# A change to a kernel

A Trainium2 kernel in raw Bass. Each change is traced through the code before it is run; then its result is given, and at the end why.

## The inputs

From the reference program:

~~~python
D_MODEL = 1024
BATCH = 1
SEQ = 1024
DEPTH = 1
DEC_BATCH = 8
DEC_SEQ = 1
PAST_LEN = 1024
PAGE_SIZE = 128
HEAD_DIM = 64
A_HEADS = 8
A_KV_HEADS = 4
A_GROUP = A_HEADS // A_KV_HEADS
D_ATTN = A_HEADS * HEAD_DIM
IDX_HEADS = 8
IDX_DIM = 64
TOPK_MAX = 256
Q_BLOCK = 128
N_BUCKETS = 32
MAX_DISTANCE = 128
H_HEADS = 8
H_KEY = 64
H_VAL = 64
D_HKEY = H_HEADS * H_KEY
D_HGRN = H_HEADS * H_VAL
HG_CHUNK = 64
D_MIX = D_ATTN + D_HGRN
EPS = 1e-6
SPLIT_WIDTHS = (D_ATTN, A_KV_HEADS * HEAD_DIM, A_KV_HEADS * HEAD_DIM, D_ATTN,
                IDX_HEADS * IDX_DIM, IDX_HEADS, IDX_DIM,
                D_HKEY, D_HKEY, D_HGRN, D_HGRN)
D_IN = sum(SPLIT_WIDTHS)
kernel_name = 'hymba_dsa_hgrn2_step'
F32 = jnp.float32
_drawn_inputs = setup_inputs
def setup_inputs(seed: int = 0) -> dict:
    key = jax.random.key(seed)
    ks = jax.random.split(key, 16)
    n_pages = PAST_LEN // PAGE_SIZE
    n_pool = (DEC_BATCH * n_pages * 5) // 4
    nrm = jax.random.normal
    page_table = jax.random.permutation(ks[0], n_pool)[:DEC_BATCH * n_pages]
    page_table = page_table.reshape(DEC_BATCH, n_pages).astype(jnp.int32)
    return {
        'x_prompt': nrm(ks[1], (BATCH, SEQ, D_MODEL), F32),
        'x_sample': nrm(ks[2], (DEC_BATCH, DEC_SEQ, D_MODEL), F32),
        'cache_k': nrm(ks[3], (DEPTH, n_pool, PAGE_SIZE, A_KV_HEADS, HEAD_DIM), F32),
        'cache_v': nrm(ks[4], (DEPTH, n_pool, PAGE_SIZE, A_KV_HEADS, HEAD_DIM), F32),
        'cache_ik': nrm(ks[5], (DEPTH, n_pool, PAGE_SIZE, IDX_DIM), F32),
        'state_hgrn': 0.5 * nrm(ks[6], (DEPTH, DEC_BATCH, H_HEADS, H_KEY, H_VAL), F32),
        'page_table': page_table,
        'rel_bias': 0.5 * nrm(ks[7], (N_BUCKETS, A_HEADS), F32),
        'ln_g': 1.0 + 0.1 * nrm(ks[8], (DEPTH, D_MODEL), F32),
        'w_in': nrm(ks[9], (DEPTH, D_MODEL, D_IN), F32) * D_MODEL ** -0.5,
        'q_norm_g': 1.0 + 0.1 * nrm(ks[10], (DEPTH, HEAD_DIM), F32),
        'k_norm_g': 1.0 + 0.1 * nrm(ks[11], (DEPTH, HEAD_DIM), F32),
        'hgrn_lb': nrm(ks[12], (DEPTH + 1, D_HKEY), F32),
        'hgrn_norm_g': 1.0 + 0.1 * nrm(ks[13], (DEPTH, H_VAL), F32),
        'w_out': nrm(ks[14], (DEPTH, D_MIX, D_MODEL), F32) * D_MIX ** -0.5,
    }
def setup_inputs(seed=0):
    import zlib
    import numpy as np
    out = dict(_drawn_inputs(seed))
    spreads = {}
    factors = {'rel_bias': 3.125, 'q_norm_g': 8.0}
    for name, (base, spread) in spreads.items():
        noise = np.random.default_rng([zlib.crc32(name.encode()), seed]).standard_normal(out[name].shape)
        drawn = base * np.exp(spread * noise) if base else spread * noise
        out[name] = __import__('jax').numpy.asarray(drawn.astype(out[name].dtype))
    for name, factor in factors.items():
        out[name] = (out[name] * factor).astype(out[name].dtype)
    return out
~~~

## The kernel

This version passes the check below. Parts that the changes do not touch are left out, as marked.

~~~python
import numpy as np
import concourse.bass as bass
from concourse import mybir
from contextlib import ExitStack
F32 = mybir.dt.float32
F32R = mybir.dt.float32r
BF16 = mybir.dt.bfloat16
F16 = mybir.dt.float16
I32 = mybir.dt.int32
ACT = mybir.ActivationFunctionType
ALU = mybir.AluOpType
AX = mybir.AxisListType
P = 128
# ... lines 14 to 17 left out
SB = 8
TT = T + SB
PAST = 1024
NPG = PAST // P
NPOOL = 80
HD = 64
AH, KVH, IH, HH = 8, 4, 8, 8
# ... lines 25 to 31 left out
UW = 256
NEAR = 2 * P
CONSTS_IN = 14 * 16
UL = 383
ROUNDS = 31
BR = SB * AH
NCAND = 8
SHIFTS = [28, 25, 23, 20, 17, 14, 11, 8, 5, 2, 0]
AGAIN = {1: 0, 9: 1}
SROUNDS = len(SHIFTS)
# ... lines 42 to 45 left out
         ("hg", 1), ("k", 0), ("q", 0), ("hg", 2), ("q", 1), ("gh", 1),
         ("hg", 3), ("v", 0), ("ga", 0), ("ga", 1)]
NU = len(UNITS)
LATE = 6
# ... lines 50 to 56 stand in the diff
VALUES_AT = [SOFT_AT + x for x in (6, 8, 10, 10, 12, 14, 16, 16)]
SHARED_FROM = SOFT_AT
ORDER = [7, 6, 5, 4, 3, NT, 2, 1, 0]
MIX_AT = [35, 37, 39, 42, 45, 48, 53, 59]
# ... lines 61 to 63 left out
def width(u):
    return XW if u == UIX else UW
# ... lines 66 to 119 left out
for _lag, _kind in ((2, "out"), (0, "intra"), (1, "keys")):
# ... lines 121 to 123 left out
SC0 = {t: sum(P * (x + 1) for x in range(2, t)) for t in range(2, NT)}
SCW = sum(P * (x + 1) for x in range(2, NT))
def hymba_step(nc, x_prompt, x_sample, w_main, w_ix, cache_kt, cache_v, cache_ikt, state, pages,
# ... lines 127 to 129 left out
    with ExitStack() as ctx:
# ... lines 131 to 149 left out
        def ge(eng, s, v):
            if v > 0:
                eng.wait_ge(s, v)
# ... lines 153 to 176 left out
        HIT = sb("bit_kept", [7], I32)
# ... lines 178 to 184 left out
        E8H = sb("head_select", [BR])
# ... lines 186 to 189 left out
        CBI = sb("candidate_bits", [SROUNDS + 1], I32)
        SAME = sb("same_row", [BR], BF16)
        KEEP = sb("bits_to_keep", [2], I32)
        FLG = sb("enough", [1], BF16)
# ... lines 194 to 200 left out
        UT = sb("bias_by_distance", [UL])
# ... lines 202 to 204 left out
        QS, KA, KB, _ = over(XR0, ("qT_stack", [AH, TT], F32R), ("kT_high", [KVH, TT], F32R),
                             ("kT_low", [KVH, TT], F32R))
        WR = sb("w_raw", [2, 4, UW])
        W0 = cur[0]
        VP = [over(W0 + o, (f"page_values_{x}", [NPG, UW], F32))[0]
              for x, o in enumerate((-8192, 0, 16384, 8192, 24576))]
        WH = sb("w_high", [2, KC, UW], F32R)
        WL = sb("w_low", [2, KC, UW], F32R)
# ... lines 213 to 217 left out
        SCS = sb("scores_sample", [PAST + 32])
# ... lines 219 to 226 left out
        QR, KR, _ = over(S0 + SCW * 2, ("q_rows", [2, 512], F32), ("k_rows", [2, KVH, 2, HD], F32))
        SQ, _ = over(S0 + SCW * 2, ("square", [512], F32))
        XRS, YST, _ = over(S0 + SCW * 4, ("x_res", [2, UW], F32), ("y_rows", [2, UW], F32))
        MSKS, _e = over(S0 + SCW * 4, ("mask_sample", [PAST + 16], BF16))
        assert _e <= R0_, (_e, R0_)
        PTP, _e = over(S0 + SCW * 4, ("prob_T", [NPG, BR], F32))
        assert _e <= R0_, (_e, R0_)
        FB, QB, _ = over(R0_, ("decay_log", [T], F32), ("hq", [T], F32))
        PSM, _ = over(cur[0], ("prob_sample", [PAST + 4], F32))
        JK0 = cur[0]
        JK = sb("flag", [PAST + 8], F16)
        CU = sb("flag_count", [PAST + 8], F16)
        QRS, KRS, _e = over(JK0, ("q_rows_sample", [512], F32), ("k_rows_sample", [KVH, 2, HD], F32))
        assert _e <= cur[0]
        IKT2, _ = over(S0 + SCW * 4, ("index_keys_T2", [PAST], F32))
        JA, _ = over(JK0, ("square_junk", [D], BF16))
        AGR, _ = over(JK0, ("agate_in", [2, 512], F32))
# ... lines 244 to 247 left out
        WR1, = over(I0, ("w_raw_1", [2, 4, UW], F32))[:1]
# ... lines 249 to 253 left out
        QD, _ = over(_e - NT * P * 4, ("q_decayed_ref", [T], F32))
        assert _e <= cur[0], (_e, cur[0])
        OSM, _ = over(I0, ("out_by_head", [SB, UW], F32))
        AO, PB, _e = over(I0, ("attn_out", [NT + 1, 512], F32), ("prob", [3, T], F32))
        KP = [over(o, (f"page_keys_{x}", [2, 512], F32))[0]
              for x, o in enumerate((W0 - 8192, W0 - 4096, W0, W0 + 4096, S0 + SCW * 2, S0 + SCW * 2 + 4096))]
        QPD, JKS, CUS, _ = over(I0, ("q_padded", [2, SB, 32], F32), ("flag_sample", [PAST + 8], F16),
                                ("flag_count_sample", [PAST + 8], F16))
        assert _e <= cur[0]
        TRF, ANT, _ = over(cur[0], ("causal_add_f", [P], F32), ("antidiagonal", [P], F32))
        VN, PN, DG, _e = over(cur[0] - 2048, ("v_new", [UW], F32), ("prob_new", [BR], F32), ("diag", [BR], F32))
# ... lines 265 to 272 left out
        ST_OFF = cur[0]
# ... lines 274 to 279 left out
        IQP, _ = over(ST_OFF + 2048, ("iq_padded", [4, BR], F32))
        RSM, _e = over(H0, ("relu_sample", [PAST + 1], F32))
# ... lines 282 to 288 left out
        def ps(bank, n=512, r=P, r0=0, o=0):
            return PSA[r0:r, bank * 512 + o:bank * 512 + o + n]
# ... lines 291 to 312 left out
        OH, REL, _ = over(ST_OFF, ("bucket_of_distance", [UL], F32), ("rel_bias", [AH], F32))
# ... lines 314 to 322 left out
        SIDE = {-1: [("products", 0)], 0: [("new_key", 0)], HGRN_AT: [("hgrn", 0)],
# ... lines 324 to 350 left out
        def inverse_root(eng, link, out, x, tmp, done=None):
# ... lines 352 to 493 left out
        def sp_tail(sp, numbers):
            def load_mix(x):
                i = ORDER[x]
                ge(sp, s["mix_transposed"], 2 * (x - 1))
                ge(sp, s["mix_attn_ready"], x - 1)
# ... lines 499 to 501 left out
            def y_part(y, a, b):
                v, x = OUTS[y]
                i = ORDER[x]
                c = slice(v * UW, (v + 1) * UW)
                return a[0, i * P:(i + 1) * P, c] if i < NT else b[:, 0, c]
            def load_res(y):
                ge(sp, s["y_ready"], y - 1)
# ... lines 509 to 522 left out
            sp.dma_start(VN[0:SB, :], v_sample[:, :, 0].rearrange("a b h d -> (a b) (h d)")).then_inc(s["new_values_in"], 16)
# ... lines 524 to 542 left out
            sp.wait_ge(s["sample_out_copied"], SB // 2)
            for kv in range(KVH):
                sp.dma_start(d_ao.rearrange("b (k g d) -> k g b d", g=2, d=HD)[kv],
                             OSM[2 * kv:2 * kv + 2, :, kv * HD:(kv + 1) * HD]).then_inc(s["sample_attn_out"], 16)
            load_mix(2)
            sp.wait_ge(s["sample_attn_out"], 16 * KVH)
# ... lines 549 to 577 left out
        def gp_tail(gp, link, numbers):
# ... lines 579 to 623 left out
            gp.memset(QPD[:, :, :, :], 0.0).then_inc(s["sample_q_cleared"], 1)
# ... lines 625 to 656 left out
        def q_parts(i):
            c = slice(i * P, (i + 1) * P)
            lo, hi = ps(3, 512, HD).rearrange("p (j t) -> p j t", t=P), ps(3, 512, P, HD).rearrange("p (j t) -> p j t", t=P)
            return c, lo, hi
        def act_query_tile(act, i):
            c, lo, hi = q_parts(i)
            act.wait_ge(s["q_rows_transposed"], i + 1)
            act.activation(QS[0:HD, 0:AH:2, c], lo, ACT.Copy)
            act.activation(QS[HD:P, 1:AH:2, c], hi, ACT.Copy).then_inc(s["q_high_ready"], 1)
        def act_sample_queries(act):
            act.wait_ge(s["sample_q_transposed"], 1)
            act.wait_ge(s["sample_q_cleared"], 1)
            for kv2 in range(2):
                for g in range(2):
                    dst = bass.AP(QPD, kv2 * HD * 512 + 2 * kv2 + g, [[512, HD], [256 + 4, 2], [4 * 32, 2], [32 + 8, 4]])
                    src = ps(6, 32, (g + 1) * HD, g * HD)\
                        .rearrange("p (c k a b) -> p c k a b", c=2, k=2, a=2)[:, :, kv2]
                    last = act.activation(dst, src, ACT.Copy)
            last.then_inc(s["sample_q_ready"], 1)
        def act_bias(act):
            act.wait_ge(s["bias_in"], 16)
            act.wait_ge(s["intra_products_ready"], NT * NG)
            act.activation(BH[:, :, :], BRAW[:, :, :], ACT.Copy).then_inc(s["bias_high_ready"], 1)
        def mix_high(act, x):
            i = ORDER[x]
            for h in (1, 0):
# ... lines 683 to 689 left out
                act.activation(XH[:, 4 * h:4 * h + 4, row0(i):row0(i) + rows(i)], src, ACT.Copy)\
                    .then_inc(s["mix_high_ready"], 1)
        def act_tail(act, link, high_w):
            def sample(kind, b):
                if kind == "hgrn":
                    act.wait_ge(s["sample_hgrn_ready"], 1)
                    act.activation(ps(6, HD, BR, o=320), ps(6, HD, BR, o=256), ACT.Square, accum_out=MN[0:BR, 0:1])
# ... lines 697 to 706 stand in the diff
                                   bias=SMS[0:BR, 1:2], accum_out=SMS[0:BR, 2:3]).then_inc(s["sample_exp_ready"], 1)
                elif kind == "weights":
                    high_w(NU + b)
                elif kind == "mix":
                    mix_high(act, b)
            for side in SIDE[-1]:
                sample(*side)
            act.wait_ge(s["ho_out"], 16 * NG)
            for m in range(NA + 1):
                if m < NA:
# ... lines 717 to 719 left out
                    ge(act, s["probs_transposed"], m - 2)
# ... lines 721 to 723 left out
                if m1 >= 0 and not by_dve(m1):
                    w = P * (tile(m1) + 1)
                    act.wait_ge(s["probs_transposed"], m1 + 1)
                    ge(act, s["attn_values_done"], (m1 - 1) // 2)
# ... lines 728 to 732 left out
                    act.activation(PTS[m1 % 3][:, :, :].rearrange("p b t -> p (b t)")[:, 0:w], ps(4, w), ACT.Copy)\
                        .then_inc(s["probs_T_act_ready"], 1)
                for side in SIDE.get(m1, ()) if m1 >= 0 else ():
                    sample(*side)
# ... lines 737 to 747 left out
        def dve_norm(dve, link, chain, i):
# ... lines 749 to 756 left out
            dve.tensor_tensor(KR[:, sl, :, 1, :], k, rep(KG[:, :], KVH), ALU.mult)
            dve.tensor_tensor(k, k, rep(KG[:, :], KVH), ALU.mult).then_inc(s["qk_normed"], 1)
        def dve_norm_sample(dve, link):
# ... lines 760 to 763 left out
            link(dve.tensor_tensor(k, k, bc(SQK[0:SB, 1, NT, AH:12], HD), ALU.mult))
            dve.tensor_tensor(q, q, rep(QG[0:SB, :], AH), ALU.mult)
            dve.tensor_tensor(k, k, rep(KG[0:SB, :], KVH), ALU.mult).then_inc(s["sample_qk_ready"], 1)
        def sample_sign(dve, link):
# ... lines 768 to 773 stand in the diff
            link(dve.tensor_scalar(JKS[HD:P, 0:PAST + 1], SCS[HD:P, 0:PAST + 1], CAND[HD:P, 6:7].bitcast(F32), None,
                                   ALU.is_ge, ALU.add, accum_out=CNT[HD:P, 6:7]))
# ... lines 776 to 782 stand in the diff
                                       ALU.bitwise_or, ALU.bitwise_and))
            else:
                link(dve.tensor_scalar(U[HD:P, 6:7], U[HD:P, 6:7], HIT[HD:P, 6:7], None, ALU.bitwise_or))
        def dve_build(dve, i):
# ... lines 787 to 814 left out
        def dve_tail(dve, link):
# ... lines 816 to 828 left out
            def mix_low(x):
                i = ORDER[x]
                c = slice(row0(i), row0(i) + rows(i))
# ... lines 832 to 837 left out
            def add_residual(y):
# ... lines 839 to 841 left out
                ge(dve, s[f"y_out{y % 2}"], 16 * (y // 2))
                dve.tensor_tensor(YST[0:r, y % 2, :], ps(OBANK[y], UW, r), XRS[0:r, y % 2, :], ALU.add)\
                    .then_inc(s["y_ready"], 1)
            def sample(kind, b):
# ... lines 846 to 858 left out
                elif kind == "round":
                    if b > 0:
                        sample_keep(dve, link, b - 1)
                    if b < SROUNDS:
                        sample_try(dve, link, b)
                elif kind == "sample_mask":
                    r = slice(HD, HD + SB)
                    flag, total = JKS[r, 0:PAST + 1], CUS[r, 0:PAST + 1]
                    sc, thr = SCS[r, 0:PAST + 1], CAND[r, 6:7].bitcast(F32)
# ... lines 868 to 877 left out
                    else:
                        link(dve.scalar_tensor_tensor(flag, sc, thr, total, ALU.is_gt, ALU.add))
                        dve.tensor_scalar(MSKS[0:SB, 0:PAST + 1], flag, -1.0, -NEG, ALU.add, ALU.mult).then_inc(s["masks_ready"], 1)
                elif kind == "logits":
# ... lines 882 to 888 stand in the diff
                        dve.wait_ge(s["sample_half_copied"], 2)
                        c = slice(b * 512, (b + 1) * 512)
                        dve.tensor_tensor(PSM[0:BR, c], PSM[0:BR, c], ps(6, 512, BR), ALU.add).then_inc(s["sample_half_masked"], 1)
                    else:
                        dve.wait_ge(s["sample_half_masked"], 2)
                        dve.wait_ge(s["new_key_score_ready"], 1)
                        link(dve.tensor_tensor(PSM[0:BR, PAST:PAST + 1], SMS[0:BR, 3:4], ps(6, 1, BR), ALU.add))
                        link(dve.reduce_max(SMS[0:BR, 0:1], PSM[0:BR, 0:PAST + 1], axis=AX.X))
                        dve.tensor_scalar(SMS[0:BR, 1:2], SMS[0:BR, 0:1], -HD ** -0.5, None, ALU.mult)\
                            .then_inc(s["sample_max_ready"], 1)
                elif kind == "probs_T":
                    dve.wait_ge(s["sample_probs_transposed"], 1)
                    dve.tensor_copy(PTP[:, :, :].rearrange("p g n -> p (g n)"), ps(6)).then_inc(s["sample_probs_T_ready"], 1)
                    dve.tensor_scalar(DG[0:BR, :], IDN[0:BR, 0:BR], PSM[0:BR, PAST:PAST + 1], None, ALU.mult)\
                        .then_inc(s["new_prob_diag_ready"], 1)
                elif kind == "prob_new":
                    dve.wait_ge(s["sample_spread"], 5)
                    dve.tensor_copy(PN[0:SB, :], ps(6, BR, SB)).then_inc(s["new_prob_ready"], 1)
# ... lines 907 to 914 left out
            for side in SIDE[-1]:
                sample(*side)
            for m in range(NA + 3):
                if m - 3 == SOFT_AT:
                    dve.wait_ge(s["sample_exp_ready"], 1)
                    link(dve.reciprocal(SMS[0:BR, 3:4], SMS[0:BR, 2:3]))
                    dve.tensor_scalar(PSM[0:BR, 0:PAST + 1], PSM[0:BR, 0:PAST + 1], SMS[0:BR, 3:4], None, ALU.mult)\
# ... lines 922 to 937 left out
                if 0 <= m1 < NA and by_dve(m1):
                    w = P * (tile(m1) + 1)
                    dve.wait_ge(s["probs_transposed"], m1 + 1)
                    ge(dve, s["attn_values_done"], (m1 - 1) // 2)
                    dve.tensor_copy(PTS[m1 % 3][:, :, :].rearrange("p b t -> p (b t)")[:, 0:w], ps(4, w))\
                        .then_inc(s["probs_T_dve_ready"], 1)
                for side in SIDE.get(m1, ()) if m1 >= 0 else ():
                    sample(*side)
# ... lines 946 to 951 left out
        def pe_build(pe, i):
# ... lines 953 to 955 left out
            ge(pe, s["k_built"], i)
            for j in range(KVH):
                last = pe.transpose(ps(2, P, o=j * P), KR[:, i % 2, j, :, :].rearrange("p a d -> p (a d)"), IDN[:, :])
            last.then_inc(s["k_rows_transposed"], 1)
            ge(pe, s["q_built"], i)
# ... lines 961 to 969 left out
        def pe_tail(pe):
            def scores(m):
# ... lines 972 to 979 left out
                ge(pe, s["probs_ready"], m - 1)
# ... lines 981 to 1004 left out
            def values(p):
                t, kv = tile(2 * p), p % KVH
                evacuated(2 * p)
                evacuated(2 * p + 1)
                if p == 0:
                    pe.wait_ge(s["values_in"], 16)
                    pe.wait_ge(s["intra_copied"], NT * NG)
# ... lines 1012 to 1017 stand in the diff
                                         PTS[(2 * p + g) % 3][:, b, :], start=b == 0, stop=b == t)
                last.then_inc(s["attn_values_done"], 1)
            def mix(x):
                i = ORDER[x]
# ... lines 1022 to 1024 left out
                if x == 0:
                    pe.wait_ge(s["sample_out_copied"], SB // 2)
                for h in range(2):
                    ge(pe, s["mix_low_ready"], 2 * x)
# ... lines 1029 to 1033 left out
            def out(y):
# ... lines 1035 to 1043 left out
                for k in range(KC):
                    for a, ww in ((XH, WH), (XL, WH), (XH, WL)):
                        last = pe.matmul(ps(OBANK[y], UW, rows(i)), a[:, k, row0(i):row0(i) + rows(i)], ww[:, sl, k, :],
                                         start=k == 0 and a is XH and ww is WH, stop=k == KC - 1 and ww is WL)
                last.then_inc(s["out_done"], 1)
            def sample(kind, b):
                if kind == "new_key":
                    pe.wait_ge(s["new_key_products_ready"], 1)
                    pe.wait_ge(s["intra_copied"], NT * NG)
                    pe.matmul(ps(7, AH, BR), E8[0:8, :], SN[0:SB, :], start=True, stop=True)
                    pe.matmul(ps(7, 1, BR, o=8), E8H[0:8, :], UT[0:8, 2 * P - 1:2 * P], start=True, stop=True)\
# ... lines 1055 to 1061 stand in the diff
                    if b == 0:
# ... lines 1063 to 1079 stand in the diff
                        pe.wait_ge(s["masks_ready"], 7)
                        pe.wait_ge(s["sample_hgrn_copied"], 1)
                    else:
                        pe.wait_ge(s["sample_half_masked"], b)
# ... lines 1084 to 1086 left out
                elif kind == "probs_T":
                    pe.wait_ge(s["sample_probs_ready"], 1)
                    for g in range(NPG):
                        last = pe.transpose(ps(6, BR, o=g * BR), PSM[0:BR, g * P:(g + 1) * P], IDN[0:BR, 0:BR])
# ... lines 1091 to 1095 left out
                elif kind == "hgrn":
                    pe.wait_ge(s["sample_half_copied"], 2)
# ... lines 1098 to 1103 left out
                elif kind == "values":
                    pair, half = b // 2, b % 2
                    if half == 0:
                        for x in (2 * pair, 2 * pair + 1):
                            pe.wait_ge(s[f"pages_in{x % 6}"], KEY_PAGES[x % 6] + 128 * (x // 6 + 1))
                        ge(pe, s["sample_out_copied"], pair)
# ... lines 1110 to 1124 stand in the diff
                elif kind == "out":
                    out(b)
            for side in SIDE[-1]:
                sample(*side)
            scores(0)
            for m in range(NA):
                if m + 1 < NA:
# ... lines 1132 to 1140 stand in the diff
                        sample(*side)
            values(NA // 2 - 1)
            for y in range(IN_LOOP, len(OUTS)):
                out(y)
# ... lines 1145 to 1147 left out
        def _(sp):
# ... lines 1149 to 1161 left out
            for dst, src in ((PT_[0:1, :], pages), (LBR[:, :, :], lbs), (BITF[:, :], c_bits),
                             (QG[:, :], q_g), (KG[:, :], k_g), (HNG[:, :], hn_g),
                             (E8[0:8, :], c_e8[0]), (E8H[0:8, :], c_e8[1]), (OH[0:32, :], c_oh), (REL[0:32, :], rel),
# ... lines 1165 to 1174 left out
            sp.dma_start(d_ut.ap(), UT[0:AH, :]).then_inc(s["bias_table_out"], 16)
            load_weights(sp, 4)
            staged = 0
            for u in range(3, NU):
# ... lines 1179 to 1185 left out
                for q, (v, form, i, c) in enumerate(jobs(u)):
# ... lines 1187 to 1195 left out
                    if kind in STAGED:
                        ge(sp, s["job_copied"], n + 1)
                        dst = {"gh": d_gh, "ga": d_ga, "q": d_q, "k": d_k}.get(kind)
# ... lines 1199 to 1201 left out
                        else:
                            dst = dst[row0(i):row0(i) + rows(i), a * UW:(a + 1) * UW]
                        sp.dma_start(dst, STG[0:rows(i), staged % 4, :]).then_inc(s[f"rows_out{staged % 4}"], 16)
                        staged += 1
                if kind == "hv":
                    ge(sp, s["job_copied"], JOB0[u + 1])
                    for hh in range(2):
                        src = HV[0:SB, NT, a * UW:(a + 1) * UW].rearrange("b (j h v) -> b h j v", h=2, v=HD)
                        sp.dma_start(d_hv.ap()[hh, :, 2 * a:2 * a + 2, :], src[:, hh]).then_inc(s["hv_out"], 16)
                if u - 3 in HGU[:NG - 1]:
                    j = HGU.index(u - 3)
                    ge(sp, s["chunk_output_copied"], NT * (j + 1))
# ... lines 1214 to 1217 left out
        def _(gp):
            chain = [0]
            def link(ins):
                chain[0] += 1
                ins.then_inc(s["gp_chain"], 1)
                gp.wait_ge(s["gp_chain"], chain[0])
            gp.memset(IQP[:, :, :], 0.0).then_inc(s["init_gp"], 1)
# ... lines 1225 to 1227 left out
            def prep(j):
                if j < NG - 1:
                    gp.wait_ge(s["decay_sums_ready"], j + 1)
                    ge(gp, s["chunk_output_ready"], NT * j)
                    ge(gp, s["state_updated"], NT * j)
                    ge(gp, s["ho_out"], 16 * j)
                    exponents(gp)
                gp.wait_ge(s["exponentials_ready"], 3 * j + 1)
                for x in range(4):
                    t = slice(x * 2 * P, (x + 1) * 2 * P)
# ... lines 1238 to 1244 left out
                for x in range(4):
                    t = slice(x * 2 * P, (x + 1) * 2 * P)
# ... lines 1247 to 1260 left out
            def load_index_keys(bp):
                if bp == 3:
                    gp.wait_ge(s["x_transposed"], 2 * KC)
                for g in range(NPG):
                    ge(gp, s[f"index_pages_in{bp}"], 16 * g)
                    dst = IKT2[:, g * P:(g + 1) * P] if bp == 3 else IKT[:, bp, g * P:(g + 1) * P]
                    col = bp * NPG + g
                    gp.indirect_dma_start(dst, None, cache_ikt.rearrange("a d k -> (a d) k"),
                                          bass.IndirectOffsetOnAxis(ap=PGX[:, col:col + 1], axis=0))\
                        .then_inc(s[f"index_pages_in{bp}"], 16)
            gp.wait_ge(s["init_gp"], 3)
            gp.iota(CBI[:, SROUNDS:SROUNDS + 1], [[0, 1]], base=0, channel_multiplier=1).then_inc(s["init_gp"], 1)
# ... lines 1273 to 1290 left out
            for u in range(2, NU):
# ... lines 1292 to 1313 left out
                for n in range(JOB0[u], JOB0[u + 1]):
                    for event in EVENTS.get(n, ()):
# ... lines 1316 to 1322 left out
        def _(act):
            chain = [0]
            def link(ins):
                chain[0] += 1
                ins.then_inc(s["act_chain"], 1)
                act.wait_ge(s["act_chain"], chain[0])
            def squares(i):
                r = rows(i)
                act.wait_ge(s[f"x_in{i}"], 16)
                ge(act, s["x_squares_ready"], i)
                act.activation(JA[0:r, :], x_buf(i)[0:r], ACT.Square,
                               accum_out=STAT[0:r, 0, i:i + 1]).then_inc(s["x_squares_ready"], 1)
            def scale_rows(i):
                act.wait_ge(s["x_roots_ready"], i // 3 + 1)
                act.activation(x_buf(i), x_buf(i), ACT.Copy, scale=STAT[:, 3, i:i + 1]).then_inc(s["x_rows_scaled_act"], 1)
            def high_x(c, ks):
                t0, cw = CHUNKS[c]
                for k in ks:
                    act.wait_ge(s["x_transposed"], KC * c + k + 1)
                    act.activation(XH[:, k, t0:t0 + cw], ps(x_bank(c, k), cw), ACT.Copy, scale=LG[:, k:k + 1])\
                        .then_inc(s["x_high_ready"], 1)
            def high_w(u):
# ... lines 1345 to 1351 left out
                elif u == NU + 1:
                    act.wait_ge(s["sample_values_done"], SB)
                    act.wait_ge(s["sample_attn_out"], 16 * KVH)
                elif u > NU + 1:
                    act.wait_ge(s["out_done"], OEND[u - NU - 2])
                for h in range(2):
# ... lines 1358 to 1361 left out
                    act.activation(WH[:, u % 2, 4 * h:4 * h + 4, 0:w], raw(u)[:, h, :, 0:w], ACT.Copy)\
                        .then_inc(s["weights_high_ready"], 1)
            def prep_log(j):
                act.wait_ge(s["job_copied"], JOB0[HGU[j] + 1])
                c = slice(j, j + 1)
# ... lines 1367 to 1380 left out
            def prep_heads(j):
                act.wait_ge(s["q_decayed_ready"], j + 1)
                for hh in range(2):
                    r = slice(hh * HD, hh * HD + HD)
                    last = act.activation(QT[r, hh, :], QD[r, :], ACT.Copy)
                last.then_inc(s["q_by_head_ready"], 1)
            def chunk(kind, j, c):
                n = NT * j + c
                if kind == "intra":
                    act.wait_ge(s["intra_products_ready"], n + 1)
                    ge(act, s["chunk_output_ready"], n - 1)
                    src = ps(6 + n % 2, 256).rearrange("p (i h t) -> p i h t", h=2, t=SUB)
                    for i in range(NSUB):
                        w = SUB * (i + 1)
                        act.activation(ATB[0:w, n % 2, :, i * SUB:(i + 1) * SUB], src[0:w, i], ACT.Copy)
                    act.activation(KTN[:, n % 2, :], ps(6 + n % 2, P, o=256), ACT.Copy).then_inc(s["intra_copied"], 1)
                elif kind == "keys":
                    act.wait_ge(s["state_part_ready"], n + 1)
                    ge(act, s["state_updated"], n - 1)
                    for hh in range(2):
                        r, o = slice(hh * HD, (hh + 1) * HD), hh * HD
                        last = act.activation(TMP[r, n % 2, o:o + HD], ps(5, HD, o + HD, o, o), ACT.Copy,
                                              scale=DE[r, 1, c:c + 1])
                    last.then_inc(s["state_part_decayed"], 1)
                else:
                    act.wait_ge(s["chunk_output_ready"], n + 1)
                    if c == 0:
                        ge(act, s["ho_out"], 16 * j)
# ... lines 1409 to 1413 left out
                    act.activation(HO[:, c, :], ps(4, P), ACT.Copy, scale=HD ** -0.5).then_inc(s["chunk_output_copied"], 1)
            staged = [0]
            def evac(unit, q):
# ... lines 1417 to 1422 left out
                if kind == "iq":
# ... lines 1424 to 1426 left out
                    dst = slice(t0 + lo - 2 * P, t0 + hi - 2 * P)
                    act.activation(IQS[0:HD, 2 * j, dst], ps(bank, hi - lo, HD, o=lo), ACT.Copy)
                    last = act.activation(IQS[HD:P, 2 * j + 1, dst], ps(bank, hi - lo, P, HD, lo), ACT.Copy)
                    if c == 2:
                        act.wait_ge(s["init_gp"], 1)
                        iqp = IQP[:, :, :].rearrange("p a b -> p (a b)")
                        for hh in range(2):
                            for b2 in range(2):
                                last = act.activation(
                                    iqp[b2 * HD:(b2 + 1) * HD, 8 * b2 + 2 * j + hh:4 * BR:BR + 16],
                                    ps(bank, SB, (hh + 1) * HD, hh * HD, 256)[:, b2:SB:2], ACT.Copy)
                elif kind == "ix":
                    t0, cw = CHUNKS[c]
                    hi = min(T - t0, cw)
                    act.activation(IXT[0:XW, t0:t0 + cw], ps(bank, cw, XW), ACT.Copy)
                    act.activation(IA[0:HD, t0:t0 + hi], ps(bank, hi, HD), ACT.Copy)
                    last = act.activation(IB[HD:P, t0:t0 + hi], ps(bank, hi, HD), ACT.Copy)
# ... lines 1444 to 1454 left out
                elif kind == "hv":
                    last = act.activation(HV[0:r, i, a * UW:(a + 1) * UW], ps(bank, UW, r), ACT.Copy)
                elif kind in STAGED:
                    g = staged[0]
                    ge(act, s[f"rows_out{g % 4}"], 16 * (g // 4))
                    last = act.activation(STG[0:r, g % 4, :], ps(bank, UW, r),
                                          ACT.Silu if kind in ("gh", "ga") else ACT.Copy)
                    if kind in ("q", "k"):
                        h0 = AH if kind == "k" else a * 4
                        for h in range(4):
                            last = act.activation(ps(bank, HD, r, o=UW + h * HD), ps(bank, HD, r, o=h * HD), ACT.Square,
# ... lines 1466 to 1468 left out
            def index_rows():
                act.wait_ge(s["job_copied"], IX_JOBS)
                act.activation(IKNEW[0:HD, :], IXT[0:HD, T:TT:2], ACT.Copy)
                act.activation(IKNEW[HD:P, :], IXT[0:HD, T + 1:TT:2], ACT.Copy).then_inc(s["new_index_keys_ready"], 1)
                for g, (lo, hi) in enumerate(((0, 5), (5, NT), (NT, NT + 1))):
# ... lines 1474 to 1477 left out
                    act.activation(IW[0:r, lo:hi, :], src[:, :, HD:XW], ACT.Copy, scale=float(IH ** -0.5 * HD ** -0.5))
                    act.activation(IKN[0:r, lo:hi, :], src[:, :, 0:HD], ACT.Copy).then_inc(s["index_rows_copied"], 1)
                act.wait_ge(s["bias_table_ready"], 1)
                act.activation(UT[0:AH, :], ps(4, UL, AH), ACT.Copy, scale=8.0).then_inc(s["bias_table_copied"], 1)
            def index_relu(m):
# ... lines 1483 to 1485 left out
                ge(act, s["index_scores_added"], m - 1)
                act.activation(RB[:, m % 2, 0:w], ps(4 + 2 * (m % 2), w), ACT.Relu).then_inc(s["index_relu_ready"], 1)
            def lower_bounds():
# ... lines 1489 to 1491 left out
                link(act.activation(NOML[:, :], OML[:, :], ACT.Copy, scale=-1.0))
# ... lines 1493 to 1504 left out
            for u in (0, *range(2, NU)):
# ... lines 1506 to 1509 left out
                for q in range(len(jobs(u))):
# ... lines 1511 to 1528 left out
                    if n == KEYS_ROWS_AT:
                        index_rows()
                    for m in ITEMS_AT.get(n, ()):
                        index_relu(m)
# ... lines 1533 to 1539 stand in the diff
                        j = HGU.index(u - 1)
                        if q == EXP_AT[j][0]:
                            prep_exp(j, 0)
                        if q == EXP_AT[j][1]:
# ... lines 1544 to 1548 left out
                    for event in EVENTS.get(n, ()):
# ... lines 1550 to 1560 left out
        def _(dve):
            chain = [0]
            def link(ins):
                chain[0] += 1
                ins.then_inc(s["dve_chain"], 1)
                dve.wait_ge(s["dve_chain"], chain[0])
# ... lines 1567 to 1572 left out
            def x_roots(g):
                c = slice(3 * g, 3 * g + 3)
# ... lines 1575 to 1596 left out
            def constants():
# ... lines 1598 to 1600 left out
                number = CBI[:, SROUNDS:SROUNDS + 1]
                for x, r in ((0, 2), (1, SROUNDS - 1)):
                    dve.memset(KEEP[:, x:x + 1], -2 ** (SHIFTS[r] + 3))
                link(dve.tensor_scalar(number, number, 56, None, ALU.bitwise_and))
                for r in range(SROUNDS):
                    dve.tensor_scalar(CBI[:, r:r + 1], number, float(SB), 2.0 ** (SHIFTS[r] - 3), ALU.max, ALU.mult)
                dve.tensor_tensor(OML[:, :], LBR[:, 0, :], LBR[:, 1, :], ALU.subtract).then_inc(s["init_dve"], 1)
            def low_index(n, u, i, c):
# ... lines 1609 to 1614 left out
                else:
                    lo, hi = max(2 * P - t0, 0), min(T - t0, cw)
                    j = 2 * UNITS[u][1] + i
                    dst = slice(t0 + lo - 2 * P, t0 + hi - 2 * P)
# ... lines 1619 to 1634 left out
            def index_weights():
# ... lines 1636 to 1640 left out
                link(dve.tensor_copy(SAME[HD:P, :], ps(5, BR, P, HD)))
                dve.memset(SAME[HD:HD + SB, :], 0.0)
# ... lines 1643 to 1645 left out
            def sample_scores():
                dve.wait_ge(s["sample_index_summed"], 1)
                dve.tensor_copy(SCS[HD:P, 0:PAST + 1], ps(4, PAST + 1, P, HD)).then_inc(s["sample_index_ready"], 1)
# ... lines 1649 to 1659 left out
            def rounds(a, b):
                start = chain[0]
                with dve.Fori(a, b) as it:
# ... lines 1663 to 1667 left out
                    dve.tensor_scalar(HIT[:, 0:6], CNT[:, 0:6], float(TOPK), BITF[:, bass.ds(it, 1)],
                                      ALU.is_ge, ALU.mult).then_inc(s["dve_chain"], 1)
                    dve.wait_ge(s["dve_chain"], done + 8)
                    dve.tensor_tensor(U[:, 0:6], U[:, 0:6], HIT[:, 0:6], ALU.bitwise_or).then_inc(s["dve_chain"], 1)
# ... lines 1672 to 1693 left out
            for u in (0, 2, 3):
                for q, (v, form, i, c) in enumerate(jobs(u)):
# ... lines 1696 to 1708 left out
                    for m in ITEMS_AT.get(n, ()):
# ... lines 1710 to 1738 left out
        def _(pe):
# ... lines 1740 to 1752 left out
            def chunk(kind, j, c):
# ... lines 1754 to 1756 left out
                if kind == "intra":
# ... lines 1758 to 1760 left out
                    ge(pe, s["intra_copied"], n - 1)
# ... lines 1762 to 1769 left out
                elif kind == "keys":
                    pe.wait_ge(s["intra_copied"], n + 1)
                    ge(pe, s["state_part_decayed"], n)
                    pe.matmul(ps(5, P), KTN[:, n % 2, :], v, start=True, stop=True).then_inc(s["state_part_ready"], 1)
                else:
                    ge(pe, s["state_updated"], n)
                    ge(pe, s["chunk_output_copied"], n)
# ... lines 1777 to 1786 left out
            def index_item(m):
# ... lines 1788 to 1795 left out
                ge(pe, s["index_relu_ready"], m - 1)
# ... lines 1797 to 1802 left out
            def index_rows():
# ... lines 1804 to 1812 left out
                pe.matmul(ps(5, BR, P, HD), E8H[0:8, :], E8H[0:8, :], start=True, stop=True).then_inc(s["bias_table_ready"], 1)
            def sample_index():
                pe.wait_ge(s["index_relu_ready"], len(ITEMS))
                pe.wait_ge(s["const_in"], CONSTS_IN)
                pe.wait_ge(s["new_index_keys_ready"], 1)
                for bp in range(4):
# ... lines 1819 to 1825 stand in the diff
                pe.wait_ge(s["sample_index_relu"], 1)
                pe.wait_ge(s["index_weights_selected"], 1)
                for c, w in ((0, 512), (1, 512), (2, 1)):
                    last = pe.matmul(ps(4 + c, w, P, HD), WSEL[0:BR, :], RSM[0:BR, c * 512:c * 512 + w], start=True, stop=True)
                last.then_inc(s["sample_index_summed"], 1)
            def unit(group):
                begun = set()
                for q, (u, form, i, c) in enumerate(jobs(group)):
# ... lines 1834 to 1845 left out
                    items = ITEMS_AT.get(n - 1, ())
# ... lines 1847 to 1873 left out
                    for event in EVENTS.get(n, ()):
# ... lines 1875 to 1883 left out
_OUTS = [(1, T, D), (SB, 1, D), (1, 1, T, KVH, HD), (1, 1, T, KVH, HD), (1, 1, T, HD), (1, 1, HH, HD, HD),
         (1, SB, 1, KVH, HD), (1, SB, 1, KVH, HD), (1, SB, 1, HD), (1, SB, HH, HD, HD)]
def _columns():
# ... lines 1887 to 1889 left out
    for kind, a in UNITS:
# ... lines 1891 to 1894 left out
        else:
            out.append([(part[kind] + a * UW, UW)])
# ... lines 1897 to 1926 left out
def kernel(**inputs):
# ... lines 1928 to 1936 left out
    main += [unit_layout(w_out[:, c * UW:(c + 1) * UW]) for c in range(NUO)]
    data = {
# ... lines 1939 to 1941 left out
        "cache_v": x["cache_v"][0].reshape(-1, P, UW),
# ... lines 1943 to 1958 left out
    for i, shape in enumerate(_OUTS):
        args.append(nc.dram_tensor(f"out_{i}", shape, F32, kind="ExternalOutput").ap())
    hymba_step(nc, *args)
    r = _run(nc, [arrays], core_ids=[0])
    return tuple(r.results[0][f"out_{i}"] for i in range(len(_OUTS)))
~~~

## The check

Each version is built for the chip and then run in the instruction-level simulator with its race detector on. The run must end, and the outputs must be finite and agree with the reference within bounds. A version can fail by a data race, a semaphore race, a deadlock, NaN or inf, wrong values, a read of memory that it has not written, or a refusal by the build. The simulator fills memory that was never written with NaN and refuses most reads of bytes that still belong to an earlier tile.

## Change 1, to the kernel above

~~~diff
--- before.py
+++ after.py
@@ -50,7 +50,7 @@
 NUO = D // UW
 UIX = UNITS.index(("ix", 0))
 XW = IH + HD
-KEYS_AT = [-1, 3, 5, 7, 9, 11, 13, 15]
+KEYS_AT = [-1, 3, 5, 7, 12, 13, 14, 16]
 HGRN_AT = KEYS_AT[-1] + 1
 MASK_AT = [HGRN_AT + 1 + c for c in range(3)]
 SOFT_AT = MASK_AT[-1]
@@ -697,10 +697,10 @@
                     act.activation(HOSM[0:BR, :], ps(6, HD, BR, o=256), ACT.Copy).then_inc(s["sample_hgrn_copied"], 1)
                 elif kind == "values" and b % 2 == 1:
                     act.wait_ge(s["sample_values_done"], b + 1)
-                    o = b // 2 % 2 * UW
-                    act.activation(OSM[0:SB, b // 2, :], ps(6, UW, AH, 0, o), ACT.Copy)
-                    act.activation(OSM[0:SB, b // 2 + 4, :], ps(6, UW, 32 + AH, 32, o), ACT.Copy)\
-                        .then_inc(s["sample_out_copied"], 1)
+                    for y in range(4):
+                        last = act.activation(OSM[0:SB, b // 2 + y % 2 * 4, y // 2 * P:y // 2 * P + P],
+                                              ps(6, P, 32 * y + AH, 32 * y, b // 2 % 2 * P), ACT.Copy)
+                    last.then_inc(s["sample_out_copied"], 1)
                 elif kind == "mask" and b == 2:
                     act.wait_ge(s["sample_max_ready"], 1)
                     act.activation(PSM[0:BR, 0:PAST + 1], PSM[0:BR, 0:PAST + 1], ACT.Exp, scale=HD ** -0.5,
@@ -768,6 +768,8 @@
             link(dve.tensor_scalar(JK[HD:P, 0:PAST + 1], SCS[HD:P, 0:PAST + 1], 0.0, None, ALU.is_ge, ALU.add,
                                    accum_out=CNT[HD:P, 6:7]))
             link(dve.tensor_scalar(XM[HD:P, 6:7], CNT[HD:P, 6:7], float(TOPK), -1.0, ALU.is_lt, ALU.mult))
+        def flags_at(r):
+            return ps(6, 1, P, HD, 256 + r) if r >= KEYS_AT[3] - 1 else ps(7, 1, P, HD, 3 * P + r)
         def sample_try(dve, link, r):
             link(dve.tensor_scalar(CAND[HD:P, 6:7], U[HD:P, 6:7], CBI[HD:P, r:r + 1], XM[HD:P, 6:7],
                                    ALU.bitwise_or, ALU.bitwise_xor))
@@ -776,7 +778,9 @@
             dve.tensor_scalar(FLG[HD:P, :], CNT[HD:P, 6:7], float(TOPK), None, ALU.is_ge).then_inc(s["sample_flags_ready"], 1)
         def sample_keep(dve, link, r):
             dve.wait_ge(s["sample_flags_summed"], r + 1)
-            link(dve.tensor_scalar(HIT[HD:P, 6:7], ps(6, 1, P, HD, r), 2.0 ** SHIFTS[r], None, ALU.mult))
+            dve.tensor_scalar(HIT[HD:P, 6:7], flags_at(r), 2.0 ** SHIFTS[r], None, ALU.mult)\
+                .then_inc(s["sample_flags_read"], 1)
+            dve.wait_ge(s["sample_flags_read"], r + 1)
             if r in AGAIN:
                 x = AGAIN[r]
                 link(dve.tensor_scalar(U[HD:P, 6:7], U[HD:P, 6:7], HIT[HD:P, 6:7], KEEP[HD:P, x:x + 1],
@@ -882,7 +886,10 @@
                     if b == 0:
                         dve.wait_ge(s["early_outputs_stored"], 48)
                     dve.wait_ge(s["sample_keys_done"], 4 * b + 4)
-                    dve.tensor_copy(PSM[0:BR, b * 512:(b + 1) * 512], ps(6, 512, BR)).then_inc(s["sample_half_copied"], 1)
+                    for kh in range(2):
+                        c = slice(b * 512 + kh * 256, b * 512 + kh * 256 + 256)
+                        last = dve.tensor_copy(PSM[0:BR, c], ps(6, 256, BR * (kh + 1), BR * kh))
+                    last.then_inc(s["sample_half_copied"], 1)
                 elif kind == "mask":
                     dve.wait_ge(s["sample_spread"], b + 2)
                     if b < 2:
@@ -1012,6 +1019,8 @@
                     pe.wait_ge(s["new_key_score_ready"], 1)
                 if kv == 0:
                     ge(pe, s["attn_out_ready"], NT - 1 - t)
+                if p < KVH:
+                    pe.wait_ge(s["sample_flags_read"], min(2 * p + 2, KEYS_AT[3] - 1))
                 for b in range(t + 1):
                     for g in range(2):
                         last = pe.matmul(ps(7, P, (g + 1) * HD, g * HD, kv * P), VT[:, b, kv * HD:(kv + 1) * HD],
@@ -1055,7 +1064,8 @@
                         .then_inc(s["sample_spread"], 1)
                 elif kind == "round" and b > 0:
                     pe.wait_ge(s["sample_flags_ready"], b)
-                    pe.matmul(ps(6, 1, P, HD, b - 1), SAME[HD:P, :], FLG[HD:P, :], start=True, stop=True)\
+                    ge(pe, s["sample_half_copied"], sum(m < b for m in KEYS_AT) // 4)
+                    pe.matmul(flags_at(b - 1), SAME[HD:P, :], FLG[HD:P, :], start=True, stop=True)\
                         .then_inc(s["sample_flags_summed"], 1)
                 elif kind == "keys":
                     c, p = b // 4, b % 4
@@ -1063,17 +1073,21 @@
                         pe.wait_ge(s["sample_q_ready"], 1)
                     if p == 0:
                         ge(pe, s["sample_half_copied"], c)
+                    if c == 1:
+                        pe.wait_ge(s["sample_flags_read"], SROUNDS)
                     for x in range(2):
                         pe.wait_ge(s[f"pages_in{(2 * b + x) % 6}"], 64 * ((2 * b + x) // 6 + 1))
                     if p == 3 and c == 1:
                         for x in range(2):
-                            pe.matmul(ps(6, P, 32 * x + 32, 32 * x, 512 - P), E8H[0:8, 0:32], UT[0:8, P - 1:2 * P - 1],
+                            pe.matmul(ps(6, P, 32 * x + 96, 32 * x + 64, 256 - P), E8H[0:8, 0:32], UT[0:8, P - 1:2 * P - 1],
                                       start=False, stop=False)
                     for blk in range(2):
-                        for x in range(2):
-                            last = pe.matmul(ps(6, 512, 32 * x + 32, 32 * x), QPD[:, blk, p + 4 * x, :],
-                                             KP[(2 * b + x) % 6][:, blk, :], start=p == 0 and blk == 0,
-                                             stop=p == 3 and blk == 1)
+                        for kh in range(2):
+                            for x in range(2):
+                                g = 2 * kh + x
+                                last = pe.matmul(ps(6, 256, 32 * g + 32, 32 * g), QPD[:, blk, p + 4 * x, :],
+                                                 KP[(2 * b + x) % 6][:, blk, 256 * kh:256 * kh + 256],
+                                                 start=p == 0 and blk == 0, stop=p == 3 and blk == 1)
                     last.then_inc(s["sample_keys_done"], 1)
                 elif kind == "mask":
                     if b == 0:
@@ -1110,15 +1124,17 @@
                     if b == 0:
                         pe.wait_ge(s["new_values_in"], 16)
                         pe.wait_ge(s["new_prob_ready"], 1)
-                    out_ = [ps(6, UW, 32 * x + AH, 32 * x, pair % 2 * UW) for x in range(2)]
+                    out_ = [ps(6, P, 32 * y + AH, 32 * y, pair % 2 * P) for y in range(4)]
                     for g in range(4 * half, 4 * half + 4):
-                        for x in range(2):
+                        for y in range(4):
+                            x, c = y % 2, slice(y // 2 * P, y // 2 * P + P)
                             h = slice(AH * (pair + 4 * x), AH * (pair + 4 * x + 1))
-                            last = pe.matmul(out_[x], PTP[:, g, h], VP[(2 * pair + x) % 5][:, g, :], start=g == 0, stop=False)
+                            last = pe.matmul(out_[y], PTP[:, g, h], VP[(2 * pair + x) % 5][:, g, c], start=g == 0, stop=False)
                     if half == 1:
-                        for x in range(2):
+                        for y in range(4):
+                            x, c = y % 2, slice(y // 2 * P, y // 2 * P + P)
                             h = slice(AH * (pair + 4 * x), AH * (pair + 4 * x + 1))
-                            last = pe.matmul(out_[x], PN[0:SB, h], VN[0:SB, :], start=False, stop=True)
+                            last = pe.matmul(out_[y], PN[0:SB, h], VN[0:SB, c], start=False, stop=True)
                     last.then_inc(s["sample_values_done"], 1)
                 elif kind == "mix":
                     mix(b)
@@ -1132,9 +1148,9 @@
                     scores(m + 1)
                 if m >= 3 and m % 2 == 1:
                     values((m - 3) // 2)
-                    for side in SIDE.get(m, ()):
-                        if side[0] in ("keys", "values"):
-                            sample(*side)
+                for side in SIDE.get(m, ()):
+                    if side[0] in ("keys", "values"):
+                        sample(*side)
                 transposes(m)
                 for side in SIDE.get(m, ()):
                     if side[0] not in ("keys", "values"):
@@ -1533,7 +1549,9 @@
                     if n == SAMPLE_AT:
                         act.wait_ge(s["early_outputs_stored"], 32)
                         act.wait_ge(s["sample_index_done"], 4)
-                        act.activation(RSM[0:BR, :], ps(4, PAST + 1, BR), ACT.Relu).then_inc(s["sample_index_relu"], 1)
+                        for c in range(2):
+                            act.activation(RSM[0:BR, c * 512:(c + 1) * 512], ps(4 + c, 512, BR * (c + 1), BR * c), ACT.Relu)
+                        act.activation(RSM[0:BR, PAST:PAST + 1], ps(6, 1, BR), ACT.Relu).then_inc(s["sample_index_relu"], 1)
                     if u - 1 in HGU and q == 1:
                         prep_log(HGU.index(u - 1))
                     if u - 1 in HGU:
@@ -1819,7 +1837,7 @@
                     pe.wait_ge(s[f"index_pages_in{bp}"], 16 * NPG)
                     for c in range(2):
                         keys = IKT2[:, c * 512:(c + 1) * 512] if bp == 3 else IKT[:, bp, c * 512:(c + 1) * 512]
-                        pe.matmul(ps(4 + c, 512, BR), IQP[:, bp, :], keys, start=bp == 0, stop=bp == 3)
+                        pe.matmul(ps(4 + c, 512, BR * (c + 1), BR * c), IQP[:, bp, :], keys, start=bp == 0, stop=bp == 3)
                     pe.matmul(ps(6, 1, BR), IQP[:, bp, :], IKNEW[:, bp:bp + 1], start=bp == 0, stop=bp == 3)\
                         .then_inc(s["sample_index_done"], 1)
             def sample_index_sum():
~~~

### Trace

**Step 1. The hunks in order.**
- `KEYS_AT` changes, and with it everything derived from it: `HGRN_AT`, `MASK_AT`, `SOFT_AT`, `VALUES_AT`, `SHARED_FROM`.
- ACT "values": four copies of 128 columns out of bank 6, one per quadrant, into OSM; increments `sample_out_copied`.
- `flags_at`: bank 7 column 384+r for r < 6, bank 6 column 256+r after that.
- `sample_keep`: new semaphore `sample_flags_read`.
- DVE logits: two copies of 256 columns from partitions 0-63 and 64-127 of bank 6.
- PE `values(p)`: wait on `sample_flags_read` for p < 4.
- PE "round": wait on `sample_half_copied`, matmul into `flags_at`.
- PE "keys": wait for 11 flags read, four quadrants of 256 columns, bias into quadrants 2 and 3.
- PE sample "values": four quadrants of 128 columns.
- PE loop: "keys"/"values" sides run on every m, not only odd m >= 3.
- ACT RSM relu and PE sample index: the second half moves to bank 5, partitions 64-127.

**Step 2. Derived constants.** Before: `KEYS_AT[-1]` = 15, HGRN_AT = 16, MASK_AT = 17, 18, 19, SOFT_AT = 19, and VALUES_AT = 25, 27, 29, 29, 31, 33, 35, 35. After: 16, 17, then 18, 19, 20, SOFT_AT = 20, and VALUES_AT = 26, 28, 30, 30, 32, 34, 36, 36. These values are even, which is why the PE loop hunk drops the odd condition. `MIX_AT = [35, 37, 39, 42, 45, 48, 53, 59]` is a literal and does not move. Does anything require the last "values" to precede the first "mix"? Step 8 follows this.

**Step 3. Flags in bank 7.** `values(p)` with kv = 3 writes columns 384-511, where the early flags lie. The printed `sum(m < b for m in KEYS_AT)` suggests round b sits at m = b; the SIDE lines are left out. On that reading PE issues flags 0 and 1 at m = 1 and 2, then `values(0)` at m = 3 waits for min(2, 6) = 2. At m = 5 the wait is 4, at m = 7 it is 6, and at m = 9 it is min(8, 6) = 6. Every flag in bank 7 is therefore read before each values burst. Can the m = 3 wait starve? DVE round 2 follows probs_transposed 3, issued at m = 2, and `scores(4)` is issued before `values(0)`. The new-key result occupies partitions 0-63 of bank 7 while flags use 64-127. The PSUM page says different quadrants of one bank do not collide.

**Step 4. Flags in bank 6.** Flag 6 comes with round 7, after the keys at m = 7 (block 3, first half) on PE. It writes column 262 in quadrants 2 and 3; the keys use columns 0-255 and their groups are closed. Its start clears bits, not data. Does the DVE half copy collide with it? For b = 7 the wait count is 3 // 4 = 0, so nothing on PE holds it. If DVE runs round 7 before the logits, `sample_keep(6)` waits for the flag and the copy follows. If it runs them the other way round, the two can overlap. The order is in left-out lines, so this stays open. For b = 8 the count is 4 // 4 = 1 and PE waits for the first half copy. Keys with c = 1 wait for `sample_flags_read` = 11, produced by rounds 1 to 11, before m = 12. Its producer needs `transposes(11)` and earlier work, all ahead of it on PE.

**Step 5. Keys arithmetic.** g = 2·kh + x takes partitions 32g to 32g+31 and key columns 256·kh onward. DVE copies partitions 0-63 to PSM columns b·512 onward and 64-127 to the next 256. Rows 0-63 are the x pair in both cases. The bias was at columns 384-511 of the half; that is kh = 1, columns 128-255, and the code gives offset 256 - 128 = 128 in quadrants 64 + 32x. Each quadrant's first matmul has start at p = 0, blk = 0, so the bias with start=False adds where bits are set. The layout agrees.

**Step 6. Sample values and their copy.** PE y writes quadrant y with x = y % 2 and columns y // 2 · 128. ACT reads quadrant y into `OSM[0:SB, b // 2 + y % 2 * 4, y // 2 * P...]`. For b = 1: heads 0 and 4, two column halves each. For b = 7: heads 3 and 7, PSUM offset 128. The mapping matches. PE waits `sample_out_copied >= pair` before each pair, so the same-bank read is over.

**Step 7. Sample index.** c = 1 writes bank 5, partitions 64-127, and ACT reads the same range into `RSM[0:BR, 512:1024]`. Column 1024 still comes from bank 6. The later sum into bank 5, partitions 64-127, waits for `sample_index_relu`, incremented by the last of three in-order ACT instructions. PE's sample index waits for all of `index_relu_ready`. Nothing breaks here.

**Step 8. Last values against first mix.** In PE `mix(x)`: `if x == 0: pe.wait_ge(s["sample_out_copied"], SB // 2)`, which is 4. The fourth increment comes from ACT "values" with b = 7, after `act.wait_ge(s["sample_values_done"], b + 1)` = 8. `sample_values_done` reaches 8 only by PE "values" b = 7.

Old order at m = 35: values sides 6 and 7 first, then `transposes(35)`, then mix 0. The wait could be met, with no slack.

New order, with SIDE placing each kind at its table entry: at m = 35 PE runs `scores(36)`, `values(16)`, `transposes(35)`, then mix 0. Only values blocks 0 to 5 have been issued (26, 28, 30, 30, 32, 34), so `sample_values_done` = 6 and `sample_out_copied` is at most 3. PE waits for 4. Blocks 6 and 7 are at m = 36, behind that wait on the same queue.

**Step 9. Could another path meet it?** `sample_out_copied` is incremented in the printed code only by ACT at odd b, once per pair; the hunk keeps one increment, on `last`. Other engines cannot issue PE's matmuls. The lines that build SIDE from `MIX_AT` are left out. If they added an offset of one or more, the cycle would vanish. The printed literal, the old last value of 35 and the ordering of "values" before other sides all fit direct use.

**Step 10. Weighing.** The quadrant packing of keys, values and index agrees with its readers. The possible bank 6 overlap at round 7 depends on hidden order. The cycle at m = 35 holds on every schedule: PE waits for copy 4, ACT waits for values 8, and PE has these behind its wait. The forecast is a hang, with the one reservation about the hidden SIDE lines.

Verdict before the run: it deadlocks (chance of passing: 21 in 100).

### Result

The version deadlocked.

~~~text
DeadlockException: Deadlock detected!
simulate(): machine quiescent with 50 timeline(s) still parked — deadlock:
  core 0 I-1048: parked on SemWait { wait: SyncWait { sync_type: semaphore, id: 164, ant_name: Some("sample_values_done"), wait_mode: sem_ge_imm, wait_value: Some(8), wait_reg: None }, receive_overhead_ns: 0 }
  core 0 I-11293: parked on SemWait { wait: SyncWait { sync_type: semaphore, id: 168, ant_name: Some("sample_out_copied"), wait_mode: sem_ge_imm, wait_value: Some(4), wait_reg: None }, receive_overhead_ns: 29 }
  core 0 I-2562: parked on SemWait { wait: SyncWait { sync_type: semaphore, id: 162, ant_name: Some("mix_in0"
~~~

## Trying a fix

Step 8 found this cycle. The wait on `sample_out_copied` for 4 is PE's in `mix(0)`; the wait on `sample_values_done` for 8 needs blocks 6 and 7, queued behind it. Shifting `KEYS_AT` set it off. The line naming `mix_in0` is cut; it likely follows from these.

~~~diff
--- before.py
+++ after.py
@@ -55,5 +55,5 @@
 MASK_AT = [HGRN_AT + 1 + c for c in range(3)]
 SOFT_AT = MASK_AT[-1]
-VALUES_AT = [SOFT_AT + x for x in (6, 8, 10, 10, 12, 14, 16, 16)]
+VALUES_AT = [SOFT_AT + x for x in (6, 8, 10, 10, 12, 13, 15, 15)]
 SHARED_FROM = SOFT_AT
 ORDER = [7, 6, 5, 4, 3, NT, 2, 1, 0]
~~~

Blocks 5, 6 and 7 return to items 33, 35 and 35, so PE issues the last values before `mix(0)`, ACT can make copy 4, and other sides set against item 35 keep their old order. The first five blocks still follow the later softmax. Page loads and buffer reuse rest partly on left-out lines, and so does the bank 6 overlap of step 4. The repair is more likely than not to pass. Chance of passing: 77 in 100.

The patched version passed the check.

The run confirms that blocks 6 and 7 issued before `mix(0)` end the hang; it was not run on a chip. The patch cures the fault and keeps the last keys at 16. It tightens the spacing of the last blocks. No run shows that block 5 had to move from 34 to 33. `MIX_AT` stays a literal beside derived tables, and the message's `mix_in0` line was read by a guess at left-out lines. The message names no engine, and `sp_tail` also waits for `sample_out_copied` to reach 4.

## Why change 1 failed

A queue cannot pass a wait whose increment depends on its own later instructions. The rule comes from the code, and the run bears it out. Before the change the last value blocks shared item 35 with mix 0, and the loop runs "values" before `transposes(m)` and the other sides. The Trainium skill's debugging page names unsatisfiable semaphore waits as a cause of hangs, so a chip would hang too (not run).

The trace in hindsight. The forecast of a hang was right, by the real cause: step 8 decided it, and its counts recount correctly. The patched run answers step 9's doubt about an offset: moving only the last value blocks ended the hang, and with mix 0 at item 36 or later blocks 6 and 7 would have preceded it already.

Step 2 is incomplete in "These values are even, which is why the PE loop hunk drops the odd condition": the keys at 12, 14 and 16 are even as well and need the hunk whatever `VALUES_AT` holds. The patched version keeps the hunk with value blocks at 26, 28, 30, 30, 32, 33, 35, 35, even and odd.

Step 6 mislabels the copies as "heads 0 and 4" and "heads 3 and 7". The second index of `OSM` is the sample: the store maps `OSM[2 * kv:2 * kv + 2, :, ...]` to `g b d`, so the heads are the partitions. The copies for b = 1 hold samples 0 and 4, and those for b = 7 hold samples 3 and 7. The mapping itself still matches.

Steps 3, 4, 8 and 9 rested on left-out SIDE lines. Step 4's possible bank 6 overlap at round 7 is untouched by the patched version, which ran with no race reported; what orders the pair is not printed.

To carry over. When a change moves one schedule table from which others are derived, recompute every derived slot and compare it with tables left as literals. A wait must not stand on a queue before work of that same queue which the awaited count needs, directly or through another engine.
